# A change to a kernel

A Trainium2 kernel in Tile for eight cores. Each change is traced through the code before it is run; then its result is given, and at the end why.

## The reference

~~~python
import jax, jax.numpy as jnp
from jax import lax
import numpy as np
D_MODEL = 1024
BATCH = 1
SEQ = 2048
DEPTH = 1
D_MIX = D_MODEL
HEAD_DIM = 64
ATTN_WIDTH = D_MIX // 2
ATTN_HEADS = ATTN_WIDTH // HEAD_DIM
CONV_DIM = D_MIX - ATTN_WIDTH
CONV_GROUPS = 8
CONV_K = 3
D_FF = 2816
BLOCK_Q = 128
EPS = 1e-6
N_MOD = 6
IN_SPLITS = (ATTN_WIDTH, 2 * ATTN_WIDTH, 3 * ATTN_WIDTH, 3 * ATTN_WIDTH + ATTN_HEADS,
             3 * ATTN_WIDTH + ATTN_HEADS + CONV_DIM, 3 * ATTN_WIDTH + ATTN_HEADS + 2 * CONV_DIM)
D_IN = 3 * ATTN_WIDTH + ATTN_HEADS + 3 * CONV_DIM
kernel_name = "hymba_fox_shortconv_convffn_adaln"
def rmsnorm(x, g):
    xf = x.astype(jnp.float32)
    xf = xf * lax.rsqrt(jnp.mean(xf * xf, axis=-1, keepdims=True) + EPS)
    return (xf * g.astype(jnp.float32)).astype(x.dtype)
def causal_dwconv(u, w):
    s = u.shape[1]
    up = jnp.pad(u, ((0, 0), (CONV_K - 1, 0), (0, 0)))
    y = w[0] * up[:, 0:s]
    for k in range(1, CONV_K):
        y = y + w[k] * up[:, k:k + s]
    return y
def forgetting_attention(q, k, v, logf):
    b, s, h, dh = q.shape
    fcum = jnp.cumsum(logf, axis=1)
    fcum = jnp.transpose(fcum, (0, 2, 1))
    scale = 1.0 / np.sqrt(dh)
    outs = []
    for i in range(s // BLOCK_Q):
        q0, q1 = i * BLOCK_Q, (i + 1) * BLOCK_Q
        qb = q[:, q0:q1]
        kb = k[:, :q1]
        vb = v[:, :q1]
        logits = jnp.einsum('bqhd,bkhd->bhqk', qb, kb).astype(jnp.float32) * scale
        logits = logits + fcum[:, :, q0:q1, None] - fcum[:, :, None, :q1]
        q_pos = q0 + jnp.arange(BLOCK_Q)
        k_pos = jnp.arange(q1)
        causal = k_pos[None, :] <= q_pos[:, None]
        logits = jnp.where(causal[None, None], logits, -jnp.inf)
        p = jax.nn.softmax(logits, axis=-1).astype(v.dtype)
        outs.append(jnp.einsum('bhqk,bkhd->bqhd', p, vb))
    return jnp.concatenate(outs, axis=1)
def hybrid_layer(x, c_act, w_ada, b_ada, norm1_g, w_in, b_forget, q_norm_g, k_norm_g,
                 conv_mix_w, w_out, norm2_g, w_up, ffn_conv_w, w_down):
    b, s, _ = x.shape
    mod = (c_act @ w_ada + b_ada)[:, None, :]
    sh1, sc1, g1, sh2, sc2, g2 = jnp.split(mod, N_MOD, axis=-1)
    h = rmsnorm(x, norm1_g) * (1 + sc1) + sh1
    proj = h @ w_in
    q, k, v, fg, xin, bg, cg = jnp.split(proj, IN_SPLITS, axis=-1)
    q = rmsnorm(q.reshape(b, s, ATTN_HEADS, HEAD_DIM), q_norm_g)
    k = rmsnorm(k.reshape(b, s, ATTN_HEADS, HEAD_DIM), k_norm_g)
    v = v.reshape(b, s, ATTN_HEADS, HEAD_DIM)
    logf = jax.nn.log_sigmoid((fg + b_forget).astype(jnp.float32))
    attn = forgetting_attention(q, k, v, logf).reshape(b, s, ATTN_WIDTH)
    conv = bg * causal_dwconv(cg * xin, conv_mix_w)
    mixed = jnp.concatenate([attn, conv], axis=-1)
    x = x + g1 * (mixed @ w_out)
    h2 = rmsnorm(x, norm2_g) * (1 + sc2) + sh2
    u = causal_dwconv(h2 @ w_up, ffn_conv_w)
    u_gate, u_val = jnp.split(u, 2, axis=-1)
    y = (jax.nn.silu(u_gate) * u_val) @ w_down
    return x + g2 * y
def setup_float32(seed: int = 0) -> dict:
    key = jax.random.key(0)
    ks = jax.random.split(key, 16)
    f32 = jnp.float32
    nrm = lambda k, shape, std: jax.random.normal(k, shape, f32) * std
    return {
        "x": nrm(ks[0], (BATCH, SEQ, D_MODEL), 1.0),
        "c": nrm(ks[1], (BATCH, D_MODEL), 1.0),
        "w_ada": nrm(ks[2], (DEPTH, D_MODEL, N_MOD * D_MODEL), 0.5 * D_MODEL ** -0.5),
        "b_ada": nrm(ks[3], (DEPTH, N_MOD * D_MODEL), 0.02),
        "norm1_g": 1.0 + nrm(ks[4], (DEPTH, D_MODEL), 0.02),
        "w_in": nrm(ks[5], (DEPTH, D_MODEL, D_IN), D_MODEL ** -0.5),
        "b_forget": jax.random.uniform(ks[6], (DEPTH, ATTN_HEADS), f32, 1.0, 4.0),
        "q_norm_g": 1.0 + nrm(ks[7], (DEPTH, HEAD_DIM), 0.02),
        "k_norm_g": 1.0 + nrm(ks[8], (DEPTH, HEAD_DIM), 0.02),
        "conv_mix_w": nrm(ks[9], (DEPTH, CONV_K, CONV_DIM), CONV_K ** -0.5),
        "w_out": nrm(ks[10], (DEPTH, D_MIX, D_MODEL), D_MIX ** -0.5),
        "norm2_g": 1.0 + nrm(ks[11], (DEPTH, D_MODEL), 0.02),
        "w_up": nrm(ks[12], (DEPTH, D_MODEL, 2 * D_FF), D_MODEL ** -0.5),
        "ffn_conv_w": nrm(ks[13], (DEPTH, CONV_K, 2 * D_FF), CONV_K ** -0.5),
        "w_down": nrm(ks[14], (DEPTH, D_FF, D_MODEL), D_FF ** -0.5),
    }
def reference_float32(x, c, w_ada, b_ada, norm1_g, w_in, b_forget, q_norm_g, k_norm_g,
              conv_mix_w, w_out, norm2_g, w_up, ffn_conv_w, w_down):
    c_act = jax.nn.silu(c)
    for l in range(DEPTH):
        x = hybrid_layer(x, c_act, w_ada[l], b_ada[l], norm1_g[l], w_in[l], b_forget[l],
                         q_norm_g[l], k_norm_g[l], conv_mix_w[l], w_out[l], norm2_g[l],
                         w_up[l], ffn_conv_w[l], w_down[l])
    return x
_drawn_inputs = setup_float32
def setup_float32(seed=0):
    import zlib
    import numpy as np
    out = dict(_drawn_inputs(seed))
    spreads = {}
    factors = {'norm1_g': 6.038,
     'q_norm_g': 200.0,
     'k_norm_g': 200.0,
     'norm2_g': 63.172,
     'b_forget': 57.136}
    for name, (base, spread) in spreads.items():
        noise = np.random.default_rng([zlib.crc32(name.encode()), seed]).standard_normal(out[name].shape)
        drawn = base * np.exp(spread * noise) if base else spread * noise
        out[name] = __import__('jax').numpy.asarray(drawn.astype(out[name].dtype))
    for name, factor in factors.items():
        out[name] = (out[name] * factor).astype(out[name].dtype)
    return out
def setup_inputs():
    return {k: jnp.asarray(v).astype(jnp.bfloat16) for k, v in setup_float32(0).items()}
def reference(**inputs):
    out = reference_float32(**{k: v.astype(jnp.float32) for k, v in inputs.items()})
    return jax.tree.map(lambda v: v.astype(jnp.bfloat16), out)
~~~

## The kernel

This version passes the check below.

~~~python
import numpy as np
import concourse.bass as bass
import concourse.tile as tile
from concourse import mybir
BF = mybir.dt.bfloat16
F32 = mybir.dt.float32
ACT = mybir.ActivationFunctionType
ALU = mybir.AluOpType
AX = mybir.AxisListType
GROUPS = [list(range(8))]
EPS = 1e-6
NEG = -1e30
NF = 22
def input_shard_spec():
    cores = ("core_a", "core_b", "hbm")
    return {"w_ada": (None, None, cores), "b_ada": (None, cores)}
def kernel(tc, ins, outs):
    nc = tc.nc
    V, S, G, PE = nc.vector, nc.scalar, nc.gpsimd, nc.tensor
    pid = nc.partition_id()
    out = outs[0]
    x = ins["x"][0]
    w_in = ins["w_in"][0]
    w_up = ins["w_up"][0]
    w_down = ins["w_down"][0]
    w_out = ins["w_out"][0]
    S.preload_act_table_set("natural_log_exp_and_others")
    with (
        tc.sbuf_pool(name="wts", bufs=1) as wp,
        tc.sbuf_pool(name="keep", bufs=1) as kp,
        tc.psum_pool(name="ps", bufs=2) as pp,
    ):
        NB = [6, 6, 6, 4]
        RO = 73728
        R1 = RO + 16384
        wr = wp.tile([128, 8, 385], BF, name="wr", offset=RO)
        xt = [wp.tile([128, 1024], BF, name=f"xt{p}", offset=RO + 6176 + 2048 * p) for p in range(2)]
        xsend = [wp.tile([128, 8, 128], BF, name=f"xsend{p}", offset=RO + 10272 + 2048 * p) for p in range(2)]
        wada = wp.tile([128, 8, 768], BF, name="wada", offset=R1 + 32768)
        XT = [wp.tile([128, 8, 8, 128], BF, name=f"XT{p}", offset=R1 + 16384 * p) for p in range(2)]
        ident = kp.tile([128, 128], BF, name="ident")
        M1 = kp.tile([128, 128], BF, name="M1")
        M2 = kp.tile([128, 128], BF, name="M2")
        U = kp.tile([128, 128], F32, name="U")
        onesf = kp.tile([128, 128], F32, name="onesf")
        ones = kp.tile([128, 128], BF, name="ones")
        bones = kp.tile([128, 128], BF, name="bones")
        V.memset(ones[:], 1.0)
        V.memset(onesf[:], 1.0)
        V.memset(bones[:], 0.0)
        V.memset(bones[0:64, 0:64], 1.0)
        V.memset(bones[64:128, 64:128], 1.0)
        G.affine_select(out=ident[:], in_=ones[:], pattern=[[-1, 128]], compare_op=ALU.is_equal, fill=0.0, base=0, channel_multiplier=1)
        zb = kp.tile([128, 128], BF, name="zb")
        V.memset(zb[:], 0.0)
        G.affine_select(out=M1[:], in_=zb[:], pattern=[[-1, 128]], compare_op=ALU.is_ge, fill=NEG, base=0, channel_multiplier=1)
        G.affine_select(out=M2[:], in_=zb[:], pattern=[[1, 128]], compare_op=ALU.is_ge, fill=NEG, base=0, channel_multiplier=-1)
        G.affine_select(out=U[:], in_=onesf[:], pattern=[[1, 128]], compare_op=ALU.is_ge, fill=0.0, base=0, channel_multiplier=-1)
        mods = kp.tile([128, 8, 6], F32, name="mods")
        modf = mods[:].rearrange("p r j -> p (r j)")
        xTr = [kp.tile([128, 8, 130], BF, name=f"xTr{p}") for p in range(2)]
        mixs = [kp.tile([128, 8, 130], BF, name=f"mixs{p}") for p in range(2)]
        mixr = [kp.tile([128, 8, 130], BF, name=f"mixr{p}") for p in range(2)]
        hm = kp.tile([128, 1], F32, name="hm")
        n1g = kp.tile([128, 8], BF, name="n1g")
        n2g = kp.tile([128, 8], BF, name="n2g")
        a1 = kp.tile([128, 8], F32, name="a1")
        a2 = kp.tile([128, 8], F32, name="a2")
        fcw = kp.tile([128, 3, 44], BF, name="fcw")
        fcf = kp.tile([128, 3, 44], F32, name="fcf")
        epst = kp.tile([128, 1], F32, name="epst")
        V.memset(epst[:], EPS)
        with tc.sbuf_pool(name="ph1", bufs=1) as p1:
            SC = wp.tile([128, 10, 512], BF, name="SC", offset=49152)
            xh = SC[0:4, 8:10, :].rearrange("p a b -> p (a b)")
            xhat = [SC[:, 4 + 2 * p:6 + 2 * p, :].rearrange("p a b -> p (a b)") for p in range(2)]
            craw = p1.tile([128, 8], BF, name="craw")
            bada = p1.tile([128, 6], BF, name="bada")
            ws = p1.tile([128, 8, 385], BF, name="ws")
            gq = p1.tile([128, 1], BF, name="gq")
            cmw = p1.tile([64, 3], BF, name="cmw")
            bfg = p1.tile([1, 1], BF, name="bfg")
            nc.sync.dma_start(out=craw[:], in_=ins["c"][0].rearrange("(k p) -> p k", p=128))
            nc.sync.dma_start(out=wada[:, 0:4], in_=ins["w_ada"][0].rearrange("(k p) f -> p k f", p=128)[:, 0:4])
            nc.scalar.dma_start(out=xt[0][:], in_=x[bass.ds(pid * 128, 128), :])
            nc.sync.dma_start(out=wada[:, 4:8], in_=ins["w_ada"][0].rearrange("(k p) f -> p k f", p=128)[:, 4:8])
            nc.scalar.dma_start(out=xt[1][:], in_=x[bass.ds(pid * 128 + 1024, 128), :])
            nc.sync.dma_start(out=bada[:], in_=ins["b_ada"][0].rearrange("(j p) -> p j", p=128))
            nc.sync.dma_start(out=n1g[:], in_=ins["norm1_g"][0].rearrange("(k p) -> p k", p=128))
            w3 = w_in.rearrange("(k p) f -> p k f", p=128)
            segs = [(0, 0, 64), (512, 64, 64), (2568, 128, 64), (1544, 192, 64), (1024, 256, 64), (2056, 320, 64)]
            for src, dst, n in segs:
                nc.sync.dma_start(out=wr[:, :, dst:dst + n], in_=w3[:, :, bass.ds(pid * 64 + src, n)])
            nc.sync.dma_start(out=wr[:, :, 384:385], in_=w3[:, :, bass.ds(pid + 1536, 1)])
            for h, nm in ((0, "q_norm_g"), (64, "k_norm_g")):
                nc.sync.dma_start(out=gq[h:h + 64, :], in_=ins[nm][0].rearrange("(p o) -> p o", o=1))
            nc.sync.dma_start(out=bfg[:], in_=ins["b_forget"][0:1, bass.ds(pid, 1)])
            nc.sync.dma_start(out=cmw[:], in_=ins["conv_mix_w"][0].rearrange("t c -> c t")[bass.ds(pid * 64, 64), :])
            nc.sync.dma_start(out=xh[0:2, :], in_=x[bass.ds((pid * 128 + 2046) % 2048, 2), :])
            nc.sync.dma_start(out=xh[2:4, :], in_=x[bass.ds(pid * 128 + 1022, 2), :])
            hmt = nc.inline_tensor(np.concatenate([np.zeros((1, 128)), np.ones((7, 128))]).astype(np.float32), name="hmt")
            nc.sync.dma_start(out=hm[:], in_=hmt[bass.ds(pid, 1), :].rearrange("o p -> p o"))
            nc.sync.dma_start(out=n2g[:], in_=ins["norm2_g"][0].rearrange("(k p) -> p k", p=128))
            nc.sync.dma_start(out=fcw[:], in_=ins["ffn_conv_w"][0].rearrange("t (j p) -> p t j", p=128))
            ce = p1.tile([128, 8], F32, name="ce")
            cact = p1.tile([128, 8], BF, name="cact")
            S.activation(out=ce[:], in_=craw[:], func=ACT.Exp, scale=-1.0)
            V.tensor_scalar(out=ce[:], in0=ce[:], scalar1=1.0, scalar2=None, op0=ALU.add)
            V.reciprocal(ce[:], ce[:])
            V.tensor_tensor(out=cact[:], in0=ce[:], in1=craw[:], op=ALU.mult)
            for p in range(2):
                sq = SC[:, 2 * p:2 * p + 2, :].rearrange("p a b -> p (a b)")
                ss = p1.tile([128, 1], F32, name="ss", bufs=2)
                S.activation(out=sq, in_=xt[p][:], func=ACT.Square, accum_out=ss[:])
                S.activation(out=ss[:], in_=ss[:], func=ACT.Ln, scale=1.0 / 1024, bias=epst[:])
                S.activation(out=ss[:], in_=ss[:], func=ACT.Exp, scale=-0.5)
                V.tensor_scalar(out=xhat[p], in0=xt[p][:], scalar1=ss[:], scalar2=None, op0=ALU.mult)
                pt = pp.tile([128, 1024], BF, name="pt", tag="m", bufs=2)
                for k in range(8):
                    PE.transpose(pt[:, k * 128:k * 128 + 128], xhat[p][:, k * 128:k * 128 + 128], ident[:])
                xs2 = xsend[p][:].rearrange("p k f -> p (k f)")
                V.tensor_copy(xs2[:, 0:512], pt[:, 0:512])
                S.activation(out=xs2[:, 512:1024], in_=pt[:, 512:1024], func=ACT.Copy)
                with tc.collective(replica_groups=GROUPS, shared_outs=[XT[p][:]], sems=1) as cc:
                    inc = cc.remote_dma_broadcast_einops(XT[p][:], xsend[p][:], remote_sem=cc.sems[0], repeat="R p k f -> S p R k f")
                    cc.wait_inc(cc.sems[0], inc, acquire=[XT[p][:]])
                if p == 0:
                    pm = pp.tile([128, 512], F32, name="pm", tag="m", bufs=2)
                    for j in range(6):
                        for k in range(8):
                            PE.matmul(pm[:, j:j + 1], wada[:, k, j * 128:j * 128 + 128], cact[:, k:k + 1], start=(k == 0), stop=(k == 7))
                    modl = p1.tile([128, 6], F32, name="modl")
                    V.tensor_tensor(out=modl[:], in0=pm[:, 0:6], in1=bada[:], op=ALU.add)
                    with tc.collective(replica_groups=GROUPS, shared_outs=[mods[:]], sems=1) as cc:
                        inc = cc.remote_dma_broadcast_einops(mods[:], modl[:], remote_sem=cc.sems[0], repeat="R p j -> S p R j")
                        cc.wait_inc(cc.sems[0], inc, acquire=[mods[:]])
            wub = [wp.tile([128, 8, 2, 768], BF, name=f"wub{b}", offset=24576 * b) for b in range(3)]
            wu4 = w_up.rearrange("(k p) (h f) -> p k h f", p=128, h=2)
            for b in range(3):
                for h in range(2):
                    for q in range(2):
                        G.tensor_copy(wub[b][0:1, 4 * q, h, 0:1], XT[1][0:1, 0, 0, 0:1])
                        nc.sync.dma_start(out=wub[b][:, 4 * q:4 * q + 4, h], in_=wu4[:, 4 * q:4 * q + 4, h, 768 * b:768 * b + 768])
            V.scalar_tensor_tensor(out=a1[:], in0=modf[:, 8:16], scalar=1.0, in1=n1g[:], op0=ALU.add, op1=ALU.mult)
            V.scalar_tensor_tensor(out=a2[:], in0=modf[:, 32:40], scalar=1.0, in1=n2g[:], op0=ALU.add, op1=ALU.mult)
            sh1 = p1.tile([128, 8], BF, name="sh1")
            V.tensor_copy(sh1[:], modf[:, 0:8])
            V.tensor_copy(fcf[:], fcw[:])
            for k in range(8):
                V.tensor_scalar(out=ws[:, k], in0=wr[:, k], scalar1=a1[:, k:k + 1], scalar2=None, op0=ALU.mult)
            pb = pp.tile([128, 512], F32, name="pb", tag="m", bufs=2)
            for m in range(2):
                for k in range(8):
                    PE.matmul(pb[:, m:m + 1], wr[:, k, m * 128:m * 128 + 128], sh1[:, k:k + 1], start=(k == 0), stop=(k == 7))
            bias = p1.tile([128, 2], F32, name="bias")
            V.tensor_copy(bias[:], pb[:, 0:2])
            pb2 = pp.tile([128, 512], F32, name="pb2", tag="m", bufs=2)
            for k in range(8):
                PE.matmul(pb2[0:1, 0:129], sh1[:, k:k + 1], wr[:, k, 256:385], start=(k == 0), stop=(k == 7))
            brow = p1.tile([1, 129], F32, name="brow")
            V.tensor_copy(brow[:], pb2[0:1, 0:129])
            V.tensor_tensor(out=brow[:, 128:129], in0=brow[:, 128:129], in1=bfg[:], op=ALU.add)
            pb3 = pp.tile([128, 512], F32, name="pb3", tag="m", bufs=2)
            PE.matmul(pb3[:, 0:129], onesf[0:1, :], brow[:], start=True, stop=True)
            biasr = p1.tile([128, 129], F32, name="biasr")
            V.tensor_copy(biasr[:], pb3[:, 0:129])
            gqf = p1.tile([128, 1], F32, name="gqf")
            V.tensor_scalar(out=gqf[0:64], in0=gq[0:64], scalar1=0.125, scalar2=None, op0=ALU.mult)
            V.tensor_copy(gqf[64:128], gq[64:128])
            cmf = p1.tile([64, 3], F32, name="cmf")
            V.tensor_copy(cmf[:], cmw[:])
            for p in range(2):
                ptr = pp.tile([128, 1024], BF, name="ptr", tag="m", bufs=2)
                for k in range(8):
                    PE.transpose(ptr[:, k * 128:k * 128 + 128], xt[p][:, k * 128:k * 128 + 128], ident[:])
                V.tensor_copy(xTr[p][:, :, 2:130], ptr[:].rearrange("p (k f) -> p k f", k=8))
            pth = pp.tile([128, 8, 4], BF, name="pth", tag="m", bufs=2)
            for k in range(8):
                PE.transpose(pth[:, k, :], xh[:, k * 128:k * 128 + 128], ident[0:4, 0:4])
            wout = wp.tile([128, 8, 1024], BF, name="wout", offset=RO)
            for half in range(2):
                nc.sync.dma_start(
                    out=wout[64 * half:64 * half + 64],
                    in_=w_out[512 * half:512 * half + 512, :].rearrange("(r p) f -> p r f", p=64),
                )
            for p in range(2):
                V.tensor_copy(xTr[p][:, :, 0:2], pth[:, :, 2 * p:2 * p + 2])
            QA = p1.tile([128, 2048], BF, name="QA")
            KA = p1.tile([128, 2048], BF, name="KA")
            VB = p1.tile([128, 16, 132], BF, name="VB")
            PR = p1.tile([64, 2050], BF, name="PR")
            FG = p1.tile([128, 16], F32, name="FG")
            PF = p1.tile([128, 17], F32, name="PF")
            G.memset(QA[64:128, :], 0.0)
            G.memset(KA[64:128, :], 0.0)
            G.memset(KA[64:67, :], 1.0)
            G.memset(QA[96:99, :], 1.0)
            G.memset(VB[:, :, 64:66], 1.0)
            G.memset(PR[:, 0:2], 0.0)
            G.memset(PF[:, 0:1], 0.0)
            G.memset(mixs[0][:, 0, 0:2], 0.0)
            def split(src, n, name, terms):
                sp = p1.tile([128, n, terms], BF, name="sp" + name, bufs=4)
                V.tensor_copy(sp[:, :, 0], src)
                if terms == 2:
                    V.tensor_tensor(out=sp[:, :, 1], in0=src, in1=sp[:, :, 0], op=ALU.subtract)
                    return sp
                r = p1.tile([128, n], F32, name="r" + name, bufs=2)
                V.tensor_tensor(out=r[:], in0=src, in1=sp[:, :, 0], op=ALU.subtract)
                V.tensor_copy(sp[:, :, 1], r[:])
                V.tensor_tensor(out=sp[:, :, 2], in0=r[:], in1=sp[:, :, 1], op=ALU.subtract)
                return sp
            def rows(sp, n, terms, dst):
                pr = pp.tile([128, 512], F32, name="prow", tag="m", bufs=2)
                for t in range(n):
                    PE.matmul(pr[0:terms, t * 128:t * 128 + 128], sp[:, t, :], ident[:], start=True, stop=True)
                S.activation(out=dst, in_=pr[0:terms, 0:128 * n], func=ACT.Copy)
            def proj(c):
                p, s0 = c // 2, 4 * (c % 2)
                cols = slice(512 * c, 512 * c + 512)
                pq = pp.tile([128, 512], F32, name="pq", tag="a", bufs=2)
                for k in range(8):
                    PE.matmul(pq[:], ws[:, k, 0:128], XT[p][:, s0:s0 + 4, k, :], start=(k == 0), stop=(k == 7))
                qs = p1.tile([128, 512], F32, name="qs", bufs=2)
                sq = p1.tile([128, 512], BF, name="qsq", bufs=2)
                S.activation(out=sq[:], in_=pq[:], func=ACT.Square, bias=bias[:, 0:1])
                S.activation(out=qs[:], in_=pq[:], func=ACT.Identity, bias=bias[:, 0:1])
                pss = pp.tile([128, 512], F32, name="pss", tag="m", bufs=2)
                PE.matmul(pss[:], bones[:], sq[:], start=True, stop=True)
                rq = p1.tile([128, 512], F32, name="rq", bufs=2)
                S.activation(out=rq[:], in_=pss[:], func=ACT.Ln, scale=1.0 / 64, bias=epst[:])
                S.activation(out=rq[:], in_=rq[:], func=ACT.Exp, scale=-0.5)
                V.scalar_tensor_tensor(out=QA[0:64, cols], in0=qs[0:64], scalar=gqf[0:64], in1=rq[0:64], op0=ALU.mult, op1=ALU.mult)
                V.scalar_tensor_tensor(out=KA[0:64, cols], in0=qs[64:128], scalar=gqf[64:128], in1=rq[64:128], op0=ALU.mult, op1=ALU.mult)
                pc = pp.tile([128, 512], F32, name="pc", tag="a", bufs=2)
                for k in range(8):
                    PE.matmul(pc[:], ws[:, k, 128:256], XT[p][:, s0:s0 + 4, k, :], start=(k == 0), stop=(k == 7))
                cgs = p1.tile([64, 512], BF, name="cgs", bufs=2)
                S.activation(out=cgs[:], in_=pc[0:64], func=ACT.Identity, bias=bias[0:64, 1:2])
                V.scalar_tensor_tensor(out=PR[:, 512 * c + 2:512 * c + 514], in0=pc[64:128], scalar=bias[64:128, 1:2], in1=cgs[:], op0=ALU.add, op1=ALU.mult)
                pbg = pp.tile([64, 512], BF, name="pbg", tag="m", bufs=2)
                for t in range(4):
                    i = 4 * c + t
                    pv = pp.tile([128, 512], F32, name="pv", tag="a", bufs=2)
                    for k in range(8):
                        PE.matmul(pv[:, 0:129], XT[p][:, s0 + t, k, :], ws[:, k, 256:385], start=(k == 0), stop=(k == 7))
                    V.tensor_tensor(
                        out=VB[:, i, :].rearrange("p (a b) -> p a b", a=2)[:, :, 0:64],
                        in0=pv[:, 0:128].rearrange("p (a b) -> p a b", a=2),
                        in1=biasr[:, 0:128].rearrange("p (a b) -> p a b", a=2),
                        op=ALU.add,
                    )
                    V.tensor_tensor(out=FG[:, i:i + 1], in0=pv[:, 128:129], in1=biasr[:, 128:129], op=ALU.add)
                    PE.transpose(pbg[:, t * 128:t * 128 + 128], VB[:, i, 66:130], ident[:])
                t1 = p1.tile([64, 512], F32, name="t1", bufs=1)
                G.tensor_scalar(out=t1[:], in0=PR[:, 512 * c:512 * c + 512], scalar1=cmf[:, 0:1], scalar2=None, op0=ALU.mult)
                V.scalar_tensor_tensor(out=t1[:], in0=PR[:, 512 * c + 1:512 * c + 513], scalar=cmf[:, 1:2], in1=t1[:], op0=ALU.mult, op1=ALU.add)
                V.scalar_tensor_tensor(out=t1[:], in0=PR[:, 512 * c + 2:512 * c + 514], scalar=cmf[:, 2:3], in1=t1[:], op0=ALU.mult, op1=ALU.add)
                V.tensor_tensor(
                    out=mixs[p][64:128, s0:s0 + 4, 2:130],
                    in0=pbg[:].rearrange("p (t f) -> p t f", t=4),
                    in1=t1[:].rearrange("p (t f) -> p t f", t=4),
                    op=ALU.mult,
                )
                z = FG[:, 4 * c:4 * c + 4]
                az = p1.tile([128, 4], F32, name="az", bufs=2)
                lf = p1.tile([128, 4], F32, name="lf", bufs=2)
                V.scalar_tensor_tensor(out=az[:], in0=z, scalar=-1.0, in1=z, op0=ALU.mult, op1=ALU.max)
                S.activation(out=az[:], in_=az[:], func=ACT.Exp, scale=-1.0)
                S.activation(out=az[:], in_=az[:], func=ACT.Ln, bias=1.0)
                V.scalar_tensor_tensor(out=lf[:], in0=z, scalar=0.0, in1=az[:], op0=ALU.min, op1=ALU.subtract)
                V.tensor_tensor_scan(out=PF[:, 4 * c + 1:4 * c + 5], data0=onesf[:, 0:4], data1=lf[:], initial=PF[:, 4 * c:4 * c + 1], op0=ALU.mult, op1=ALU.add)
                pf = pp.tile([128, 512], F32, name="pf", tag="m", bufs=2)
                PE.matmul(pf[:, 0:4], U[:], lf[:], start=True, stop=False)
                PE.matmul(pf[:, 0:4], onesf[:], PF[:, 4 * c:4 * c + 4], start=False, stop=True)
                nfc = p1.tile([128, 4], F32, name="nfc", bufs=2)
                V.tensor_scalar(out=nfc[:], in0=pf[:, 0:4], scalar1=-1.0, scalar2=None, op0=ALU.mult)
                rows(split(nfc[:], 4, "f", 3), 4, 3, KA[96:99, cols])
            PTs = {}
            def a1_(i):
                n = (i + 1) * 128
                nch = (n + 511) // 512
                mx = p1.tile([128, 4], F32, name="mx", bufs=4)
                nm = p1.tile([128, 1], F32, name="nm", bufs=4)
                for ch in range(nch):
                    w = min(512, n - 512 * ch)
                    last = ch == nch - 1
                    pS = pp.tile([128, 512], F32, name="pS", tag="s", bufs=3)
                    PE.matmul(pS[:, 0:w], QA[:, i * 128:i * 128 + 128], KA[:, 512 * ch:512 * ch + w], start=True, stop=not last)
                    if last:
                        PE.matmul(pS[:, w - 128:w], ident[:], M1[:], start=False, stop=True)
                    if nch == 1:
                        V.tensor_reduce(out=nm[:], in_=pS[:, 0:w], axis=AX.X, op=ALU.max, negate=True)
                    else:
                        V.reduce_max(mx[:, ch:ch + 1], pS[:, 0:w], axis=AX.X)
                if nch > 1:
                    V.tensor_reduce(out=nm[:], in_=mx[:, 0:nch], axis=AX.X, op=ALU.max, negate=True)
                rows(split(nm[:], 1, "m", 2), 1, 2, QA[64:66, i * 128:i * 128 + 128])
            def a2_(i):
                PT = p1.tile([128, 16, 128], BF, name="PTt", bufs=3)
                PTs[i] = PT
                for j0 in range(0, i + 1, 4):
                    n = min(4, i + 1 - j0)
                    pT = pp.tile([128, 512], F32, name="pT", tag="s", bufs=3)
                    for jj in range(n):
                        j = j0 + jj
                        PE.matmul(pT[:, jj * 128:jj * 128 + 128], KA[:, j * 128:j * 128 + 128], QA[:, i * 128:i * 128 + 128], start=True, stop=(j < i))
                        if j == i:
                            PE.matmul(pT[:, jj * 128:jj * 128 + 128], ident[:], M2[:], start=False, stop=True)
                    S.activation(out=PT[:, j0:j0 + n, :], in_=pT[:, 0:128 * n].rearrange("p (a b) -> p a b", b=128), func=ACT.Exp)
            def a3_(i):
                p, s = i // 8, i % 8
                PT = PTs.pop(i)
                po = pp.tile([128, 65], F32, name="po", tag="o", bufs=1)
                for j in range(i + 1):
                    PE.matmul(po[:], PT[:, j], VB[:, j, 0:65], start=(j == 0), stop=(j == i))
                rc = p1.tile([128, 1], F32, name="rc", bufs=2)
                at = p1.tile([128, 64], BF, name="at", bufs=2)
                V.reciprocal(rc[:], po[:, 64:65])
                V.tensor_scalar(out=at[:], in0=po[:, 0:64], scalar1=rc[:], scalar2=None, op0=ALU.mult)
                pa = pp.tile([64, 128], BF, name="pa", tag="m", bufs=2)
                PE.transpose(pa[:], at[:], ident[:])
                S.activation(out=mixs[p][0:64, s, 2:130], in_=pa[:], func=ACT.Copy)
                if i < 15:
                    i2 = i + 1
                    G.tensor_copy(mixs[i2 // 8][:, i2 % 8, 0:2], mixs[p][:, s, 128:130])
            def attn(lo, hi):
                for i in range(lo, hi + 2):
                    if i < hi:
                        a1_(i)
                    if lo <= i - 1 < hi:
                        a2_(i - 1)
                    if lo <= i - 2:
                        a3_(i - 2)
            def exchange(p):
                with tc.collective(replica_groups=GROUPS, shared_outs=[mixr[p][:]], sems=1) as cc:
                    inc = cc.remote_dma_broadcast_einops(mixr[p][:], mixs[p][:], remote_sem=cc.sems[0], rearrange="R p S f -> S p R f")
                    cc.wait_inc(cc.sems[0], inc, acquire=[mixr[p][:]])
            proj(0)
            proj(1)
            attn(0, 4)
            proj(2)
            attn(4, 8)
            exchange(0)
            proj(3)
            attn(8, 16)
            exchange(1)
        wd = [
            wp.tile([128, 8, 1024], BF, name="wd0", offset=R1),
            wp.tile([128, 8, 1024], BF, name="wd1", offset=R1 + 16384),
            wp.tile([128, 6, 1024], BF, name="wd2", offset=R1 + 32768),
        ]
        wd3 = w_down.rearrange("(j p) f -> p j f", p=128)
        for b in (2, 0, 1):
            n = 8 if b < 2 else 6
            for h in range(2):
                lo, hi = h * n // 2, (h + 1) * n // 2
                nc.sync.dma_start(out=wd[b][:, lo:hi], in_=wd3[:, 8 * b + lo:8 * b + hi])
        with tc.sbuf_pool(name="ph2", bufs=1, reuse_waits="tile") as p2:
            wub.append(p2.tile([128, 8, 2, 512], BF, name="wub3"))
            for h in range(2):
                G.tensor_copy(wub[3][0:1, 0, h, 0:1], mixr[1][0:1, 0, 0:1])
                nc.sync.dma_start(out=wub[3][:, :, h], in_=wu4[:, :, h, 2304:2816])
            X1, H2 = [None, None], [None, None]
            def head(p):
                x1 = p2.tile([128, 8, 130], F32, name="x1", bufs=2)
                sq = p2.tile([128, 8, 130], BF, name="sq2", bufs=1)
                for m in range(8):
                    pw = pp.tile([128, 130], F32, name="pw", tag="a", bufs=2)
                    for r in range(8):
                        PE.matmul(pw[:], wout[:, r, m * 128:m * 128 + 128], mixr[p][:, r, :], start=(r == 0), stop=(r == 7))
                    V.scalar_tensor_tensor(out=x1[:, m], in0=pw[:], scalar=modf[:, 16 + m:17 + m], in1=xTr[p][:, m], op0=ALU.mult, op1=ALU.add)
                    S.activation(out=sq[:, m], in_=x1[:, m], func=ACT.Square)
                pn = pp.tile([128, 130], F32, name="pn", tag="m", bufs=2)
                for m in range(8):
                    PE.matmul(pn[:], ones[:], sq[:, m], start=(m == 0), stop=(m == 7))
                r2 = p2.tile([128, 130], F32, name="r2", bufs=2)
                S.activation(out=r2[:], in_=pn[:], func=ACT.Ln, scale=1.0 / 1024, bias=epst[:])
                S.activation(out=r2[:], in_=r2[:], func=ACT.Exp, scale=-0.5)
                h2 = p2.tile([128, 8, 130], BF, name="h2", bufs=2)
                for m in range(8):
                    th = p2.tile([128, 130], F32, name="th", bufs=3)
                    V.scalar_tensor_tensor(out=th[:], in0=x1[:, m], scalar=a2[:, m:m + 1], in1=r2[:], op0=ALU.mult, op1=ALU.mult)
                    S.activation(out=h2[:, m], in_=th[:], func=ACT.Identity, bias=modf[:, 24 + m:25 + m])
                if p == 0:
                    V.tensor_scalar(out=h2[:, :, 0:2], in0=h2[:, :, 0:2], scalar1=hm[:], scalar2=None, op0=ALU.mult)
                X1[p], H2[p] = x1, h2
            head(0)
            for p in range(2):
                h2 = H2[p]
                gt = p2.tile([128, NF, 128], BF, name="gt", bufs=2)
                for j in range(NF):
                    if p == 0 and j == 3:
                        head(1)
                    us = []
                    for half in range(2):
                        f = j + NF * half
                        pu = pp.tile([128, 130], F32, name="pu", tag="a" if half else "s", bufs=2 if half else 3)
                        for k in range(8):
                            PE.matmul(pu[:], wub[j // 6][:, k, half, (j % 6) * 128:(j % 6) * 128 + 128], h2[:, k, :], start=(k == 0), stop=(k == 7))
                        u = p2.tile([128, 128], F32, name=f"u{half}", bufs=2)
                        S.activation(out=u[:], in_=pu[:, 0:128], func=ACT.Copy, scale=fcf[:, 0, f:f + 1])
                        V.scalar_tensor_tensor(out=u[:], in0=pu[:, 1:129], scalar=fcf[:, 1, f:f + 1], in1=u[:], op0=ALU.mult, op1=ALU.add)
                        V.scalar_tensor_tensor(out=u[:], in0=pu[:, 2:130], scalar=fcf[:, 2, f:f + 1], in1=u[:], op0=ALU.mult, op1=ALU.add)
                        us.append(u)
                    sg = p2.tile([128, 128], F32, name="sg", bufs=2)
                    S.activation(out=sg[:], in_=us[0][:], func=ACT.Silu)
                    G.tensor_tensor(out=gt[:, j], in0=sg[:], in1=us[1][:], op=ALU.mult)
                x1 = X1[p]
                O = p2.tile([128, 1024], BF, name="O", bufs=2)
                for q in range(4):
                    for m in (2 * q, 2 * q + 1):
                        py = pp.tile([128, 128], F32, name="py", tag="s", bufs=3)
                        for j in range(NF):
                            PE.matmul(py[:], wd[j // 8][:, j % 8, m * 128:m * 128 + 128], gt[:, j], start=(j == 0), stop=(j == NF - 1))
                        oT = p2.tile([128, 128], BF, name="oT", bufs=2)
                        V.scalar_tensor_tensor(out=oT[:], in0=py[:], scalar=modf[:, 40 + m:41 + m], in1=x1[:, m, 2:130], op0=ALU.mult, op1=ALU.add)
                        pot = pp.tile([128, 128], BF, name="pot", tag="m", bufs=2)
                        PE.transpose(pot[:], oT[:], ident[:])
                        V.tensor_copy(O[:, m * 128:m * 128 + 128], pot[:])
                    OR = p2.tile([128, 8, 256], BF, name="OR", bufs=2)
                    with tc.collective(replica_groups=GROUPS, shared_outs=[OR[:]], sems=1) as cc:
                        inc = cc.remote_dma_broadcast_einops(OR[:], O[:, 256 * q:256 * q + 256], remote_sem=cc.sems[0], repeat="R p f -> S p R f")
                        cc.wait_inc(cc.sems[0], inc, acquire=[OR[:]])
                    nc.sync.dma_start(
                        out=out[0, 1024 * p:1024 * p + 1024, 256 * q:256 * q + 256].rearrange("(r t) f -> t r f", t=128),
                        in_=OR[:],
                    )
~~~

## The check

Each version is built for the chip and then run in the instruction-level simulator with its race detector on. The run must end, and the outputs must be finite and agree with the reference within bounds. A version can fail by a data race, a semaphore race, a deadlock, NaN or inf, wrong values, a read of memory that it has not written, or a refusal by the build. The simulator fills memory that was never written with NaN and refuses most reads of bytes that still belong to an earlier tile. Tile gives a tile its slot at its first write; tiles of one tag take their slots in the order in which the code first writes them, while other ready work may be reordered; a deadlock over slots is found when the kernel is built.

## Change 1, to the kernel above

~~~diff
--- before.py
+++ after.py
@@ -39,8 +39,7 @@
         wada = wp.tile([128, 8, 768], BF, name="wada", offset=R1 + 32768)
         XT = [wp.tile([128, 8, 8, 128], BF, name=f"XT{p}", offset=R1 + 16384 * p) for p in range(2)]
         ident = kp.tile([128, 128], BF, name="ident")
-        M1 = kp.tile([128, 128], BF, name="M1")
-        M2 = kp.tile([128, 128], BF, name="M2")
+        M1 = kp.tile([128, 512], F32, name="M1")
         U = kp.tile([128, 128], F32, name="U")
         onesf = kp.tile([128, 128], F32, name="onesf")
         ones = kp.tile([128, 128], BF, name="ones")
@@ -51,10 +50,8 @@
         V.memset(bones[0:64, 0:64], 1.0)
         V.memset(bones[64:128, 64:128], 1.0)
         G.affine_select(out=ident[:], in_=ones[:], pattern=[[-1, 128]], compare_op=ALU.is_equal, fill=0.0, base=0, channel_multiplier=1)
-        zb = kp.tile([128, 128], BF, name="zb")
-        V.memset(zb[:], 0.0)
-        G.affine_select(out=M1[:], in_=zb[:], pattern=[[-1, 128]], compare_op=ALU.is_ge, fill=NEG, base=0, channel_multiplier=1)
-        G.affine_select(out=M2[:], in_=zb[:], pattern=[[1, 128]], compare_op=ALU.is_ge, fill=NEG, base=0, channel_multiplier=-1)
+        V.memset(M1[:], 0.0)
+        G.affine_select(out=M1[:, 384:512], in_=M1[:, 384:512], pattern=[[-1, 128]], compare_op=ALU.is_ge, fill=NEG, base=0, channel_multiplier=1)
         G.affine_select(out=U[:], in_=onesf[:], pattern=[[1, 128]], compare_op=ALU.is_ge, fill=0.0, base=0, channel_multiplier=-1)
         mods = kp.tile([128, 8, 6], F32, name="mods")
         modf = mods[:].rearrange("p r j -> p (r j)")
@@ -66,7 +63,6 @@
         n2g = kp.tile([128, 8], BF, name="n2g")
         a1 = kp.tile([128, 8], F32, name="a1")
         a2 = kp.tile([128, 8], F32, name="a2")
-        fcw = kp.tile([128, 3, 44], BF, name="fcw")
         fcf = kp.tile([128, 3, 44], F32, name="fcf")
         epst = kp.tile([128, 1], F32, name="epst")
         V.memset(epst[:], EPS)
@@ -80,11 +76,11 @@
             gq = p1.tile([128, 1], BF, name="gq")
             cmw = p1.tile([64, 3], BF, name="cmw")
             bfg = p1.tile([1, 1], BF, name="bfg")
+            wa3 = ins["w_ada"][0].rearrange("(k p) f -> p k f", p=128)
+            nc.scalar.dma_start(out=xt[0][:], in_=x[bass.ds(pid * 128, 128), :])
             nc.sync.dma_start(out=craw[:], in_=ins["c"][0].rearrange("(k p) -> p k", p=128))
-            nc.sync.dma_start(out=wada[:, 0:4], in_=ins["w_ada"][0].rearrange("(k p) f -> p k f", p=128)[:, 0:4])
-            nc.scalar.dma_start(out=xt[0][:], in_=x[bass.ds(pid * 128, 128), :])
-            nc.sync.dma_start(out=wada[:, 4:8], in_=ins["w_ada"][0].rearrange("(k p) f -> p k f", p=128)[:, 4:8])
-            nc.scalar.dma_start(out=xt[1][:], in_=x[bass.ds(pid * 128 + 1024, 128), :])
+            for k0, k1 in ((0, 2), (2, 5), (5, 8)):
+                nc.sync.dma_start(out=wada[:, k0:k1], in_=wa3[:, k0:k1])
             nc.sync.dma_start(out=bada[:], in_=ins["b_ada"][0].rearrange("(j p) -> p j", p=128))
             nc.sync.dma_start(out=n1g[:], in_=ins["norm1_g"][0].rearrange("(k p) -> p k", p=128))
             w3 = w_in.rearrange("(k p) f -> p k f", p=128)
@@ -92,6 +88,7 @@
             for src, dst, n in segs:
                 nc.sync.dma_start(out=wr[:, :, dst:dst + n], in_=w3[:, :, bass.ds(pid * 64 + src, n)])
             nc.sync.dma_start(out=wr[:, :, 384:385], in_=w3[:, :, bass.ds(pid + 1536, 1)])
+            nc.scalar.dma_start(out=xt[1][:], in_=x[bass.ds(pid * 128 + 1024, 128), :])
             for h, nm in ((0, "q_norm_g"), (64, "k_norm_g")):
                 nc.sync.dma_start(out=gq[h:h + 64, :], in_=ins[nm][0].rearrange("(p o) -> p o", o=1))
             nc.sync.dma_start(out=bfg[:], in_=ins["b_forget"][0:1, bass.ds(pid, 1)])
@@ -101,14 +98,15 @@
             hmt = nc.inline_tensor(np.concatenate([np.zeros((1, 128)), np.ones((7, 128))]).astype(np.float32), name="hmt")
             nc.sync.dma_start(out=hm[:], in_=hmt[bass.ds(pid, 1), :].rearrange("o p -> p o"))
             nc.sync.dma_start(out=n2g[:], in_=ins["norm2_g"][0].rearrange("(k p) -> p k", p=128))
-            nc.sync.dma_start(out=fcw[:], in_=ins["ffn_conv_w"][0].rearrange("t (j p) -> p t j", p=128))
+            fcw = p1.tile([44, 3, 128], BF, name="fcw")
+            nc.sync.dma_start(out=fcw[:], in_=ins["ffn_conv_w"][0].rearrange("t (j p) -> j t p", p=128))
             ce = p1.tile([128, 8], F32, name="ce")
             cact = p1.tile([128, 8], BF, name="cact")
             S.activation(out=ce[:], in_=craw[:], func=ACT.Exp, scale=-1.0)
             V.tensor_scalar(out=ce[:], in0=ce[:], scalar1=1.0, scalar2=None, op0=ALU.add)
             V.reciprocal(ce[:], ce[:])
             V.tensor_tensor(out=cact[:], in0=ce[:], in1=craw[:], op=ALU.mult)
-            for p in range(2):
+            def xprep(p):
                 sq = SC[:, 2 * p:2 * p + 2, :].rearrange("p a b -> p (a b)")
                 ss = p1.tile([128, 1], F32, name="ss", bufs=2)
                 S.activation(out=sq, in_=xt[p][:], func=ACT.Square, accum_out=ss[:])
@@ -121,19 +119,21 @@
                 xs2 = xsend[p][:].rearrange("p k f -> p (k f)")
                 V.tensor_copy(xs2[:, 0:512], pt[:, 0:512])
                 S.activation(out=xs2[:, 512:1024], in_=pt[:, 512:1024], func=ACT.Copy)
-                with tc.collective(replica_groups=GROUPS, shared_outs=[XT[p][:]], sems=1) as cc:
-                    inc = cc.remote_dma_broadcast_einops(XT[p][:], xsend[p][:], remote_sem=cc.sems[0], repeat="R p k f -> S p R k f")
-                    cc.wait_inc(cc.sems[0], inc, acquire=[XT[p][:]])
-                if p == 0:
-                    pm = pp.tile([128, 512], F32, name="pm", tag="m", bufs=2)
-                    for j in range(6):
-                        for k in range(8):
-                            PE.matmul(pm[:, j:j + 1], wada[:, k, j * 128:j * 128 + 128], cact[:, k:k + 1], start=(k == 0), stop=(k == 7))
-                    modl = p1.tile([128, 6], F32, name="modl")
-                    V.tensor_tensor(out=modl[:], in0=pm[:, 0:6], in1=bada[:], op=ALU.add)
-                    with tc.collective(replica_groups=GROUPS, shared_outs=[mods[:]], sems=1) as cc:
-                        inc = cc.remote_dma_broadcast_einops(mods[:], modl[:], remote_sem=cc.sems[0], repeat="R p j -> S p R j")
-                        cc.wait_inc(cc.sems[0], inc, acquire=[mods[:]])
+            modl = p1.tile([128, 6], F32, name="modl")
+            with tc.collective(replica_groups=GROUPS, shared_outs=[XT[0][:], XT[1][:], mods[:]], sems=3) as cc:
+                xprep(0)
+                inc = cc.remote_dma_broadcast_einops(XT[0][:], xsend[0][:], remote_sem=cc.sems[0], repeat="R p k f -> S p R k f")
+                cc.wait_inc(cc.sems[0], inc, acquire=[XT[0][:]])
+                pm = pp.tile([128, 512], F32, name="pm", tag="m", bufs=2)
+                for j in range(6):
+                    for k in range(8):
+                        PE.matmul(pm[:, j:j + 1], wada[:, k, j * 128:j * 128 + 128], cact[:, k:k + 1], start=(k == 0), stop=(k == 7))
+                V.tensor_tensor(out=modl[:], in0=pm[:, 0:6], in1=bada[:], op=ALU.add)
+                inc = cc.remote_dma_broadcast_einops(mods[:], modl[:], remote_sem=cc.sems[1], repeat="R p j -> S p R j")
+                cc.wait_inc(cc.sems[1], inc, acquire=[mods[:]])
+                xprep(1)
+                inc = cc.remote_dma_broadcast_einops(XT[1][:], xsend[1][:], remote_sem=cc.sems[2], repeat="R p k f -> S p R k f")
+                cc.wait_inc(cc.sems[2], inc, acquire=[XT[1][:]])
             wub = [wp.tile([128, 8, 2, 768], BF, name=f"wub{b}", offset=24576 * b) for b in range(3)]
             wu4 = w_up.rearrange("(k p) (h f) -> p k h f", p=128, h=2)
             for b in range(3):
@@ -145,7 +145,6 @@
             V.scalar_tensor_tensor(out=a2[:], in0=modf[:, 32:40], scalar=1.0, in1=n2g[:], op0=ALU.add, op1=ALU.mult)
             sh1 = p1.tile([128, 8], BF, name="sh1")
             V.tensor_copy(sh1[:], modf[:, 0:8])
-            V.tensor_copy(fcf[:], fcw[:])
             for k in range(8):
                 V.tensor_scalar(out=ws[:, k], in0=wr[:, k], scalar1=a1[:, k:k + 1], scalar2=None, op0=ALU.mult)
             pb = pp.tile([128, 512], F32, name="pb", tag="m", bufs=2)
@@ -169,6 +168,10 @@
             V.tensor_copy(gqf[64:128], gq[64:128])
             cmf = p1.tile([64, 3], F32, name="cmf")
             V.tensor_copy(cmf[:], cmw[:])
+            pfc = pp.tile([128, 3, 44], BF, name="pfc", tag="m", bufs=2)
+            for t in range(3):
+                PE.transpose(pfc[:, t, :], fcw[:, t, :], ident[0:44, 0:44])
+            V.tensor_copy(fcf[:], pfc[:])
             for p in range(2):
                 ptr = pp.tile([128, 1024], BF, name="ptr", tag="m", bufs=2)
                 for k in range(8):
@@ -282,19 +285,20 @@
                 nch = (n + 511) // 512
                 mx = p1.tile([128, 4], F32, name="mx", bufs=4)
                 nm = p1.tile([128, 1], F32, name="nm", bufs=4)
+                scr = p1.tile([128, 512], BF, name="scr", bufs=1)
                 for ch in range(nch):
                     w = min(512, n - 512 * ch)
                     last = ch == nch - 1
                     pS = pp.tile([128, 512], F32, name="pS", tag="s", bufs=3)
-                    PE.matmul(pS[:, 0:w], QA[:, i * 128:i * 128 + 128], KA[:, 512 * ch:512 * ch + w], start=True, stop=not last)
+                    PE.matmul(pS[:, 0:w], QA[:, i * 128:i * 128 + 128], KA[:, 512 * ch:512 * ch + w], start=True, stop=True)
                     if last:
-                        PE.matmul(pS[:, w - 128:w], ident[:], M1[:], start=False, stop=True)
-                    if nch == 1:
-                        V.tensor_reduce(out=nm[:], in_=pS[:, 0:w], axis=AX.X, op=ALU.max, negate=True)
+                        V.tensor_tensor_reduce(
+                            out=scr[:, 0:w], in0=pS[:, 0:w], in1=M1[:, 512 - w:512], scale=1.0, scalar=3 * NEG,
+                            op0=ALU.add, op1=ALU.max, accum_out=mx[:, ch:ch + 1],
+                        )
                     else:
                         V.reduce_max(mx[:, ch:ch + 1], pS[:, 0:w], axis=AX.X)
-                if nch > 1:
-                    V.tensor_reduce(out=nm[:], in_=mx[:, 0:nch], axis=AX.X, op=ALU.max, negate=True)
+                V.tensor_reduce(out=nm[:], in_=mx[:, 0:nch], axis=AX.X, op=ALU.max, negate=True)
                 rows(split(nm[:], 1, "m", 2), 1, 2, QA[64:66, i * 128:i * 128 + 128])
             def a2_(i):
                 PT = p1.tile([128, 16, 128], BF, name="PTt", bufs=3)
@@ -304,10 +308,9 @@
                     pT = pp.tile([128, 512], F32, name="pT", tag="s", bufs=3)
                     for jj in range(n):
                         j = j0 + jj
-                        PE.matmul(pT[:, jj * 128:jj * 128 + 128], KA[:, j * 128:j * 128 + 128], QA[:, i * 128:i * 128 + 128], start=True, stop=(j < i))
-                        if j == i:
-                            PE.matmul(pT[:, jj * 128:jj * 128 + 128], ident[:], M2[:], start=False, stop=True)
+                        PE.matmul(pT[:, jj * 128:jj * 128 + 128], KA[:, j * 128:j * 128 + 128], QA[:, i * 128:i * 128 + 128], start=True, stop=True)
                     S.activation(out=PT[:, j0:j0 + n, :], in_=pT[:, 0:128 * n].rearrange("p (a b) -> p a b", b=128), func=ACT.Exp)
+                G.affine_select(out=PT[:, i, :], in_=PT[:, i, :], pattern=[[1, 128]], compare_op=ALU.is_ge, fill=0.0, base=0, channel_multiplier=-1)
             def a3_(i):
                 p, s = i // 8, i % 8
                 PT = PTs.pop(i)
@@ -407,6 +410,9 @@
                     S.activation(out=sg[:], in_=us[0][:], func=ACT.Silu)
                     G.tensor_tensor(out=gt[:, j], in0=sg[:], in1=us[1][:], op=ALU.mult)
                 x1 = X1[p]
+                OR = wp.tile([128, 8, 1024], BF, name=f"OR{p}", offset=RO if p == 0 else 0)
+                ccx = tc.collective(replica_groups=GROUPS, shared_outs=[OR[:]], sems=4, stream=f"o{p}")
+                cc = ccx.__enter__()
                 O = p2.tile([128, 1024], BF, name="O", bufs=2)
                 for q in range(4):
                     for m in (2 * q, 2 * q + 1):
@@ -418,11 +424,11 @@
                         pot = pp.tile([128, 128], BF, name="pot", tag="m", bufs=2)
                         PE.transpose(pot[:], oT[:], ident[:])
                         V.tensor_copy(O[:, m * 128:m * 128 + 128], pot[:])
-                    OR = p2.tile([128, 8, 256], BF, name="OR", bufs=2)
-                    with tc.collective(replica_groups=GROUPS, shared_outs=[OR[:]], sems=1) as cc:
-                        inc = cc.remote_dma_broadcast_einops(OR[:], O[:, 256 * q:256 * q + 256], remote_sem=cc.sems[0], repeat="R p f -> S p R f")
-                        cc.wait_inc(cc.sems[0], inc, acquire=[OR[:]])
+                    oc = OR[:, :, 256 * q:256 * q + 256]
+                    inc = cc.remote_dma_broadcast_einops(oc, O[:, 256 * q:256 * q + 256], remote_sem=cc.sems[q], repeat="R p f -> S p R f")
+                    cc.wait_inc(cc.sems[q], inc, acquire=[oc])
                     nc.sync.dma_start(
                         out=out[0, 1024 * p:1024 * p + 1024, 256 * q:256 * q + 256].rearrange("(r t) f -> t r f", t=128),
-                        in_=OR[:],
+                        in_=oc,
                     )
+                ccx.__exit__(None, None, None)
~~~

### Trace

1. The hunks, in order.
   - M1 becomes `[128, 512]` F32. M2 and `zb` go. M1 is zero except columns 384:512, which hold NEG where q < k.
   - `fcw` moves from `kp` to `p1` as `[44, 3, 128]`. It is loaded as "j t p" and turned by three transposes into `pfc` (tag "m"), then copied to `fcf`.
   - The `wada` load is cut into (0,2), (2,5), (5,8). The two `xt` loads move.
   - Three collectives become one, with `sems=3`, around `xprep(0)`, the modulation and `xprep(1)`.
   - In `a1_` the mask matmul is replaced by `V.tensor_tensor_reduce` with a new `scr`. The final reduce is now unconditional.
   - In `a2_` the M2 matmul is removed. `G.affine_select` on `PT[:, i, :]` follows the Exp.
   - OR becomes a `wp` tile at RO or 0. One collective per p has four sems and a stream name.

2. M1. The pattern `[[-1, 128]]` with multiplier 1 keeps partition − column >= 0, that is q >= k, in the score tile of `a1_`, where queries are partitions. `M1[:, 512 - w:512]` gives 384:512 for w = 128, 256:512 for w = 256 and 0:512 for w = 512. In each case the NEG triangle lands on the last 128 columns, the diagonal block. The operation stays in SBUF on GpSimd, which is legal. Aligned.

3. `wada` and `xt`. The three ranges cover k = 0..7 once. Both `xt` loads still precede their readers in the code, and the tile dependencies carry the order. Nothing is lost.

4. `fcw`. Element (t, 128j + p) goes to partition j, slot t, column p. Each transpose of a `[44, 128]` slice against `ident[0:44, 0:44]` gives `[128, 44]`, so `pfc[p, t, j]` matches the index order of `fcf`. In PSUM the starts are 0, 88 and 176 bytes, all multiples of 4, and the count 44 is even. The Trainium skill warns that a 2-byte transpose writes pairs as whole words; here every pair is an aligned word. `fcf[:]` is written before the feed-forward loop reads it.

5. The joined collective. `cc.sems[0]`, `[1]` and `[2]` each get one broadcast and one wait, so no increment of one exchange can meet another's wait. `modl` is declared before the block and written before its send. XT[0] is at R1 to R1+16384, XT[1] follows up to R1+32768, and `wada` starts at R1+32768: no overlap. Tag "m" is first written as pt, pm, pt, each evacuated by instructions that do not wait for a later tile of the tag. How the builder treats compute inside the block is not printed.

6. `a1_`. For i = 0, nch = 1: the only chunk is last, and `mx[:, 0:1]` gets max(logit + mask). For i = 7, nch = 2: chunk 0 goes through `reduce_max`, chunk 1 through the fused reduce. For i = 15, nch = 4 and mx columns 0..3 are all written. The reduce over `mx[:, 0:nch]` reads only written columns. The seed 3*NEG = -3e30 is finite and below every masked sum. One input is in PSUM and one in SBUF, as VectorE allows. `scr` is BF16, but the maximum goes to F32 `mx`; the values near -1e30 are finite in BF16. So nm is still minus the maximum over the unmasked keys only.

7. Space. `wp` ends at R1 + 32768 + 12288 = 135168 bytes. `kp` comes to about 17 KB and `p1` to about 53 KB with `scr` and `fcw` in it, near 206000 of about 212,800 with padding. `p2` loses its OR slots. It fits.

8. `a2_`. Question: what does the Exp now see above the diagonal? For j = i the matmul gives `KA` times `QA`, with rows 64:66 of QA adding nm and rows 96:99 of KA adding the forget term. No mask is added before `S.activation(..., func=ACT.Exp)`. The exponent at key k > q is logit(q, k) − max over keys <= q, which has no upper bound.

   Sizes: `q_norm_g` and `k_norm_g` are about 200 each. After normalisation each vector has norm near 8 · 200 = 1600. Their product, times 0.125, reaches 320000, and for unrelated directions its spread is about 1/8 of that, near 40000. The forget biases, 57 to 228, leave log-sigmoid near 0, so decay does not help.

   First trip, i = 0, query 0: the maximum is the single logit at key 0. Keys 1..127 are masked but present, with spread near 40000 about zero. Some of the 127 exceed the reference by far more than 88. Exp of such a number is beyond fp32 and bf16, hence +inf in `PT[:, 0, :]`. In i = 7 and i = 15 the early rows of the diagonal block have a larger set to take the maximum from, yet among 128 x 127 / 2 masked pairs many still exceed it by thousands. It happens in every block and on every core.

9. Does the select cure it? `G.affine_select` with `[[1, 128]]` and multiplier -1 keeps q − k >= 0 with keys on partitions, and fills 0.0 elsewhere. The geometry is right, and `a3_` reads PT afterwards. If it selects, the numerator and the ones column get zeros and the final values are correct. The infinities are nevertheless written by ScalarE into SBUF and read by GpSimd. In the old code NEG was added in PSUM, so Exp gave 0. Whether the simulator refuses an intermediate inf is not shown beyond the check's line that a version fails by NaN or inf.

10. OR. For p = 0 it occupies RO..RO+16384, exactly `wout`, whose last reader is `head(1)` at j = 3 of p = 0, before OR's writes. For p = 1 it occupies 0..16384 inside `wub0`, whose last readers are the p = 1 loop, also before. Peers write remotely, and the range is listed in `shared_outs`, which is the readiness declaration; its implementation is not printed. `cc.sems[q]` is used once per q. The stored slice `oc` is acquired by its own wait.

11. Weighing. Layout, indices, semaphores and space close. The one certain event on every schedule is the overflow of the unmasked Exp in the first diagonal block. The select removes it from the result, so a pass remains possible if only outputs are tested. The forecast is failure by inf on the way, at the Exp in `a2_(0)`.

Verdict before the run: it produces NaN or inf (chance of passing: 30 in 100).

### Result

The version produced NaN or inf.

~~~text
concourse.bass_interp.WorkerFailure: Worker process crashed during simulation: 1 (exit code 1), 2 (exit code 1), 3 (exit code 1), 4 (exit code 1), 5 (exit code 1), 6 (exit code 1), 7 (exit code 1), 8 (exit code 1)
Worker 1 raised bass_rust.NonfiniteError: dt.float32@pT_663_set:[[512, 128], [1, 128]]_acted has 484 nonfinite elements, 2.9541015625%
(The other workers' errors are in this exception's `raised`, and on stderr.)
~~~

## Trying a fix

Step 8 found this. Worker 1's `pT_663_set` is one 128-column Exp result, 128 × 128 = 16384 elements, and its 484 nonfinite ones are the 2.9541015625%. The diagonal block needs a bound before Exp, since step 9's select comes too late. No other Exp takes masked scores.

~~~diff
--- before.py
+++ after.py
@@ -310,4 +310,6 @@
                         j = j0 + jj
                         PE.matmul(pT[:, jj * 128:jj * 128 + 128], KA[:, j * 128:j * 128 + 128], QA[:, i * 128:i * 128 + 128], start=True, stop=True)
+                    if j0 + n == i + 1:
+                        V.tensor_scalar(out=pT[:, 128 * n - 128:128 * n], in0=pT[:, 128 * n - 128:128 * n], scalar1=80.0, scalar2=None, op0=ALU.min)
                     S.activation(out=PT[:, j0:j0 + n, :], in_=pT[:, 0:128 * n].rearrange("p (a b) -> p a b", b=128), func=ACT.Exp)
                 G.affine_select(out=PT[:, i, :], in_=PT[:, i, :], pattern=[[1, 128]], compare_op=ALU.is_ge, fill=0.0, base=0, channel_multiplier=-1)
~~~

Exp of 80 is about 5.5e34, finite in F32 and BF16, and the select still replaces every masked entry by 0.0. Kept exponents exceed 0 by at most a few units of rounding, so 80 never alters them. The clamp adds no space and writes whole F32 words to PSUM between the matmuls and the Exp, in an order the tile dependencies carry. A second fault could still show in the joined collectives or the placed OR tiles, which this run may not have reached. Chance of passing: 85 in 100.

The patched version passed the check.

The pass confirms that bounding the diagonal block before the Exp removes the overflow; the patched version was not run on a chip. Masked exponents now stop at 80 and the select still zeroes those entries. The clamp removes the inf that the check refuses, but it changes no value that `a3_` reads, so it only satisfies the check. The change's removal of `M2` and its matmul stands. It gives up a direct path from the matmuls to the last group's Exp, which now waits for a VectorE instruction. The joined collectives and placed OR tiles passed with it, yet no run tested them alone.

## Why change 1 failed

The deciding rule comes from the message: the simulator stops at an activation whose result is not finite, before a later instruction can replace it. Before the change, the `M2` matmul with `start=False, stop=True` put NEG into PSUM ahead of the Exp, so exponents above the diagonal gave 0.

On a chip the select would overwrite exactly the masked entries with 0.0 before `a3_` reads them (not run), so only the checker objects.

The trace in hindsight. Step 8 decided it, and step 9 rightly saw that the select repairs the values. Step 8's sizes stand: the root of 64 is 8, 8 · 200 is 1600, and 1600 · 1600 · 0.125 is 320000. Step 8 overstates the late blocks with "many", and its "in every block" was not shown: for unrelated keys a masked pair at i = 15 exceeds the maximum of some 1960 keys about once in 1960, so about 4 of the 8128 pairs are expected, and the failing run stopped before it could test every block. Step 7's space total was an estimate, step 5 left open the builder's handling of compute inside a collective, and step 10 the implementation of `shared_outs`; the patched version keeps those lines, so the check accepts them. The doubt in step 9, whether an intermediate inf is refused, is settled by the message: it is.

To carry over. When a causal mask is moved from before an exponential to after it, check whether the subtracted maximum covers the masked entries too; if it does not, the exponential can overflow, and this check refuses the inf even where a later select would erase it.
